# A change to a kernel

A Trainium2 kernel in Tile. Each change is traced through the code before it is run; then its result is given, and at the end why.

## The inputs

From the reference program:

~~~python
D_MODEL = 1024
BATCH = 1
SEQ = 2048
DEPTH = 1
CONV_WIDTH = D_MODEL
CONV_K = 3
N_Q_HEADS = 16
N_KV_HEADS = 4
HEAD_DIM = 64
ATTN_WIDTH = N_Q_HEADS * HEAD_DIM
KV_WIDTH = N_KV_HEADS * HEAD_DIM
WINDOW = 128
BLOCK = 128
N_BRANCHES = 2
EPS = 1e-6
NEG_INF = -1e30
IN_SIZES = (CONV_WIDTH, CONV_WIDTH, CONV_WIDTH, CONV_WIDTH,
            ATTN_WIDTH, KV_WIDTH, KV_WIDTH, ATTN_WIDTH,
            N_BRANCHES * D_MODEL)
IN_COLS = sum(IN_SIZES)
SPLIT_POINTS = tuple(int(c) for c in np.cumsum(IN_SIZES)[:-1])
kernel_name = "hybrid_shortconv_swa_sink_gated_block"
_drawn_inputs = setup_inputs
def setup_inputs(seed: int = 0) -> dict:
    key = jax.random.key(seed)
    ks = jax.random.split(key, 12)
    f32 = jnp.float32
    x = jax.random.normal(ks[0], (BATCH, SEQ, D_MODEL), f32)
    norm_g = 1.0 + 0.05 * jax.random.normal(ks[1], (DEPTH, D_MODEL), f32)
    w_in = jax.random.normal(ks[2], (DEPTH, D_MODEL, IN_COLS), f32) * D_MODEL ** -0.5
    conv_w = jax.random.normal(ks[3], (DEPTH, CONV_K, CONV_WIDTH), f32) * CONV_K ** -0.5
    q_norm_g = 1.0 + 0.05 * jax.random.normal(ks[4], (DEPTH, HEAD_DIM), f32)
    k_norm_g = 1.0 + 0.05 * jax.random.normal(ks[5], (DEPTH, HEAD_DIM), f32)
    sinks = 0.5 * jax.random.normal(ks[6], (DEPTH, N_Q_HEADS), f32)
    w_conv_out = jax.random.normal(ks[7], (DEPTH, CONV_WIDTH, D_MODEL), f32) * CONV_WIDTH ** -0.5
    w_attn_out = jax.random.normal(ks[8], (DEPTH, ATTN_WIDTH, D_MODEL), f32) * ATTN_WIDTH ** -0.5
    gate_b = 0.02 * jax.random.normal(ks[9], (DEPTH, N_BRANCHES * D_MODEL), f32)
    w_out = jax.random.normal(ks[10], (DEPTH, D_MODEL, D_MODEL), f32) * D_MODEL ** -0.5
    return {"x": x, "norm_g": norm_g, "w_in": w_in, "conv_w": conv_w,
            "q_norm_g": q_norm_g, "k_norm_g": k_norm_g, "sinks": sinks,
            "w_conv_out": w_conv_out, "w_attn_out": w_attn_out,
            "gate_b": gate_b, "w_out": w_out}
def setup_inputs(seed=0):
    import zlib
    import numpy as np
    out = dict(_drawn_inputs(seed))
    spreads = {}
    factors = {'q_norm_g': 8.0, 'k_norm_g': 8.0, 'sinks': 200.0, 'gate_b': 8.0}
    for name, (base, spread) in spreads.items():
        noise = np.random.default_rng([zlib.crc32(name.encode()), seed]).standard_normal(out[name].shape)
        drawn = base * np.exp(spread * noise) if base else spread * noise
        out[name] = __import__('jax').numpy.asarray(drawn.astype(out[name].dtype))
    for name, factor in factors.items():
        out[name] = (out[name] * factor).astype(out[name].dtype)
    return out
~~~

## The kernel

This version passes the check below. Parts that the changes do not touch are left out, as marked.

~~~python
from contextlib import ExitStack
import concourse.bass as bass
import concourse.tile as tile
from concourse import mybir
from concourse.masks import make_identity
from concourse._compat import with_exitstack
F32 = mybir.dt.float32
F32R = mybir.dt.float32r
I32 = mybir.dt.int32
AF = mybir.ActivationFunctionType
ALU = mybir.AluOpType
AX = mybir.AxisListType
P = 128
D = 1024
KC = D // P
T = 1024
H = 512
HB = H // P
NB = T // P
NH = 16
NKV = 4
G = NH // NKV
HD = 64
UC = 256
KP = KC // 2
# ... lines 26 to 32 left out
KV_BIG, W_FROM = 2, 10
W_LOADS = 0
KV_ORDER = 0
N_TAP, N_B = 3 * KC, 2 * KC
C_B, C_Q, C_K = N_TAP, N_TAP + N_B, N_TAP + N_B + 1
C_G = C_K + 1
C_S = C_G + KC
NC = C_S + NKV * 4
COL_V, COL_B, COL_C, COL_Z = 0, 1024, 2048, 3072
COL_Q, COL_K, COL_VV, COL_ZA = 4096, 5120, 5376, 5632
COL_GA, COL_GB = 6656, 7680
LH, UH = slice(0, HD), slice(HD, P)
QUADS = [slice(32 * k, 32 * k + 32) for k in range(4)]
# ... lines 46 to 51 stand in the diff
def block_kernel(
    ctx: ExitStack,
    tc: tile.TileContext,
    x: bass.AP,
# ... lines 56 to 72 stand in the diff
    rawpool = ctx.enter_context(tc.tile_pool(name="rawpool", bufs=2))
    big = ctx.enter_context(tc.tile_pool(name="big", bufs=19))
    upool = ctx.enter_context(tc.tile_pool(name="upool", bufs=2))
    small = ctx.enter_context(tc.tile_pool(name="small", bufs=12))
    ps_x = ctx.enter_context(tc.tile_pool(name="ps_x", bufs=2, space=bass.MemoryType.PSUM))
    ps_y = ctx.enter_context(tc.tile_pool(name="ps_y", bufs=1, space=bass.MemoryType.PSUM))
    ps_s = ctx.enter_context(tc.tile_pool(name="ps_s", bufs=1, space=bass.MemoryType.PSUM))
    ps_m = ctx.enter_context(tc.tile_pool(name="ps_m", bufs=3, space=bass.MemoryType.PSUM))
    dram = ctx.enter_context(tc.tile_pool(name="dram", bufs=1, space=bass.MemoryType.DRAM))
    def slot(shape, dt, name):
        return big.tile(shape, dt, tag="big", name=name)
    def optile(name, shape=(P, 2, H), dt=F32R):
        return oppool.tile(list(shape), dt, tag="op", name=name)
    def bank(name):
        return ps_x.tile([P, H], F32, tag="x", name=name)
    def mbank(name):
        return ps_m.tile([P, HB, P], F32, tag="m", name=name)
    ET = mybir.EngineType
    ctx.enter_context(tc.manual_schedule(
        engines={ET.PE, ET.Activation, ET.DVE, ET.Pool, ET.SP}))
    q2d = [[dram.tile([P, 2 * NB, 2, 2, HD], F32, name=f"q2d{t}_{j}") for j in range(NKV)]
           for t in range(NT)]
    kd = [dram.tile([NKV, P, 2, T], F32, name=f"kd{t}") for t in range(NT)]
    vd = dram.tile([NKV, HD, S // HD + 2, P], F32, name="vd")
# ... lines 97 to 102 stand in the diff
        return slice(q * H, (q + 1) * H)
    cols = consts.tile([P, NC], F32, name="cols")
    nc.scalar.dma_start(cols, consts_in)
    zero = slot([P, H], F32R, "zero")
    zf = zero.bitcast(F32)
    nc.vector.memset(zf, 0.0)
    seen = small.tile([P, 1], F32, tag="sx", bufs=4, name="seen")
# ... lines 110 to 112 left out
    ones = slot([P, P], F32, "ones")
    nc.gpsimd.memset(ones, 1.0)
    mask_f = slot([P, 2, HD], F32, "mask_f")
# ... lines 116 to 125 left out
    nsink_r = consts.tile([P, NKV, 2, 2], F32, name="nsink_r")
    gqk = consts.tile([P, 1], F32, name="gqk")
    hbias = consts.tile([P, 2 * KC], F32, name="hbias")
    def zero_prev():
        for j in range(NKV):
            nc.gpsimd.dma_start(vd[j, :, 0:2].rearrange("k n d -> k (n d)"), zf[LH, 0 : 2 * P])
# ... lines 132 to 139 left out
    def tap(i, c):
        return cols[:, i * KC + c : i * KC + c + 1]
    halo = consts.tile([P, KC, 2], F32, name="halo")
    class Woven:
# ... lines 144 to 150 left out
        def chain(self, *steps):
            left = list(steps)
            def step():
                left.pop(0)()
            self.steps.extend([step] * len(steps))
# ... lines 156 to 170 left out
    def rsqrt(a, n, name, src, scale, then):
# ... lines 172 to 174 left out
        steps = [
            lambda: ts(out=a, in0=src, scalar1=scale, scalar2=EPS, op0=ALU.mult, op1=ALU.add),
            lambda: ts(out=t.bitcast(I32), in0=a.bitcast(I32), scalar1=1, scalar2=None,
                       op0=ALU.logical_shift_right),
            lambda: ts(out=r.bitcast(I32), in0=t.bitcast(I32), scalar1=-1, scalar2=RSQRT_MAGIC,
                       op0=ALU.mult, op1=ALU.add)]
        for _ in range(3):
            steps += [
                lambda: nc.vector.tensor_tensor(out=t, in0=r, in1=r, op=ALU.mult),
                lambda: stt(out=t, in0=t, scalar=-0.5, in1=a, op0=ALU.mult, op1=ALU.mult),
                lambda: stt(out=r, in0=t, scalar=1.5, in1=r, op0=ALU.add, op1=ALU.mult)]
        return vec.chain(*steps, lambda: then(r))
    def split(hi, lo, src):
        nc.scalar.copy(hi, src)
        return vec.tensor_tensor(out=lo, in0=src, in1=hi.bitcast(F32), op=ALU.subtract)
    def add(o, a, b, eng=None):
        return (eng or vec).tensor_tensor(out=o, in0=a, in1=b, op=ALU.add)
    def sub(o, a, b, eng=None):
        return (eng or vec).tensor_tensor(out=o, in0=a, in1=b, op=ALU.subtract)
    def mul(o, a, b, eng=None):
        return (eng or vec).tensor_tensor(out=o, in0=a, in1=b, op=ALU.mult)
    plan, raws, ready, used, todo = [], {}, [], [0], []
    WRING, RAWS = 8, 4
# ... lines 198 to 214 stand in the diff
        n, h = divmod(i, 2)
        kind, srcs, key = plan[n]
        if n not in raw_of:
            raw_of[n] = rawpool.tile(
                [P, 2, 2, H], F32, tag="raw", name="w" + "_".join(str(i) for i in key) + "_raw")
        both = raw_of[n]
        if kind == "R":
            raw = both[:, h]
            for p in range(2):
                nc.sync.dma_start(raw[:, p], srcs[(2 * h + p) * P : (2 * h + p + 1) * P])
                for c in FIRST_X.get((i, p), ()):
# ... lines 226 to 234 stand in the diff
            w, c0 = srcs
            nc.sync.dma_start(raw, w[c0 // UC, h].rearrange("r (j c) -> r j c", c=UC))
        raws[i] = raw
        rawlive[0] += 1
    def ahead_loads():
        n = todo[0][0] if todo else len(ready)
        while len(raws) < min(2 * len(plan), 2 * n + 4) and rawlive[0] < RAWS:
            load_half()
    def wpair(name):
        return [wpool.tile([P, KP * UC], F32R, tag="w", name=f"{name}{i}") for i in "hl"]
    def pieces_of(n):
        kind, srcs, key = plan[n]
        name = "w" + "_".join(str(i) for i in key)
        w = {}
        def two(hi, lo, src):
            return (lambda: nc.scalar.copy(hi, src),
                    lambda: vec.tensor_tensor(
                        out=lo, in0=src, in1=hi.bitcast(F32), op=ALU.subtract))
        if kind == "R":
            return w, []
        if kind in "SP":
            def pair(h, m1, m2, nm):
                hi, lo = (v.rearrange("p (i j c) -> p i j c", i=2, c=P) for v in wpair(f"{name}_{nm}"))
                for i, m in enumerate((m1, m2)):
                    w[m] = (hi[:, i], lo[:, i])
                raw = raws[2 * n]
                return two(hi, lo, raw[:, h] if summed else raw[:, :, h])
            summed = []
            if kind == "P":
                return w, [(2, 2 * h, lambda h=h: pair(h, (h, 0), (h, 1), f"p{h}")) for h in range(2)]
            def single():
                hl = wpool.tile([P, 2, KP, P], F32R, tag="w", name=f"{name}_d")
                w[4] = (hl[:, 0], hl[:, 1])
                return two(hl[:, 0], hl[:, 1], raws[2 * n + 1][:, 1, 1])
# ... lines 269 to 276 stand in the diff
                return (lambda: None, f)
            def of_sums(*args):
                summed[0]()
                return pair(*args)
            return w, [(2, 0, lambda: pair(0, 1, 2, "a")), (1, 0, single), (0, 0, sums),
                       (2, 0, lambda: of_sums(0, 6, 5, "s")), (2, 2, lambda: of_sums(1, 3, 7, "t"))]
        def part(p):
            hi, lo = (v.rearrange("p (j c) -> p j c", c=UC) for v in wpair(f"{name}_{p}"))
            w[p] = (hi, lo)
            return two(hi, lo, raws[2 * n + p])
        return w, [(2, 0, lambda: part(0)), (2, 2, lambda: part(1))]
    def open_prep():
        n = len(ready)
        if n >= len(plan):
            return False
        w, pieces = pieces_of(n)
        ready.append(w)
        todo.extend((n, i) + p for i, p in enumerate(pieces))
        return True
    def piece():
# ... lines 297 to 299 left out
        need = [2 * n + i] if plan[n][0] in "TP" else [2 * n, 2 * n + 1][: 1 + min(i, 1)]
# ... lines 301 to 306 left out
    def force(n, m):
        while m not in ready[n]:
            ab = piece()
            assert ab is not None, (plan[n], m, live)
            for f in ab:
                f()
    def unit(key):
        n = used[0]
        assert plan[n][2] == key, (plan[n][2], key)
        while len(ready) <= n:
            open_prep()
        used[0] += 1
        return n
    Y = ps_y.tile([P, H], F32, tag="y", name="Y")
# ... lines 321 to 323 left out
    def product(ps, u, n, ops, start):
        force(u, n)
        hi, lo = ready[u][n]
        for j in range(KP):
            b = ops[n][j]
            for i, (w, m) in enumerate(((hi, 0), (hi, 1), (lo, 0))):
                nc.tensor.matmul(
                    ps, lhsT=w[:, j, :], rhs=b[:, m, :],
                    start=start and j == 0 and i == 0, stop=j == KP - 1 and i == 2,
# ... lines 333 to 338 left out
    def sunit(key, ops, fin, two=False):
        u = unit(key)
        nm = "_".join(str(i) for i in key)
        xb = bank(f"X{nm}")
        product(xb, u, 1, ops, True)
        nc.scalar.copy(Y, xb)
        yield
        if two:
            product(xb, u, 2, ops, False)
            fin(0, 0, xb)
            yield
        vb = bank(f"V{nm}")
        product(vb, u, 5, ops, True)
        s5 = spare(f"s5{nm}")
        nc.scalar.copy(s5, vb)
        yield
        product(Y, u, 6, ops, False)
        add(vb, s5, Y)
        yield
        if not two:
            product(xb, u, 2, ops, False)
            fin(0, 0, xb)
            yield
        product(Y, u, 7, ops, False)
        fin(1, 1, (Y, s5))
        yield
        product(vb, u, 3, ops, False)
        fin(0, 1, vb)
        yield
        product(Y, u, 4, ops, False)
        fin(1, 0, Y)
        yield
    def qunit(key, ops, fin):
        u = unit(key)
        nm = "_".join(str(i) for i in key)
        for q in range(2):
            for i in range(2):
                ps = bank(f"Q{nm}_{i}_{q}")
                for p in range(2):
                    force(u, (i, p))
                    hi, lo = ready[u][i, p]
                    for j in range(KP):
                        b = ops[B_AT[p, q]][j]
                        for k, (w, m) in enumerate(((hi, 0), (hi, 1), (lo, 0))):
                            nc.tensor.matmul(
                                ps, lhsT=w[:, j, :], rhs=b[:, m, :],
                                start=p == 0 and j == 0 and k == 0, stop=p == 1 and j == KP - 1 and k == 2)
                    if p:
                        fin(i, q, ps)
                        live[0] -= 2 * q
                    yield
    def kv_by_token(places, banks):
        for blocks, chunks, last in places:
            for c in chunks:
                hi, lo = ready[c // 4][c // 2 % 2]
# ... lines 394 to 418 left out
    def x_load(t, b, eng):
        xt = optile(f"x{t}_{b}", (P, D), F32)
# ... lines 421 to 423 left out
    def x_square(xt, ss, i, junk=None):
# ... lines 425 to 444 left out
    def op_split(t, m, j, src, ops):
        o = new_op(f"h{t}", m, j, ops)
        split(o[:, 0], o[:, 1], src)
# ... lines 448 to 452 left out
    def third(c, st):
        raw = st["raw"]
        sub(raw[c - 1, 1], raw[c, 1], raw[c - 1, 1])
    def norm_r(t, c, st):
        x_norm(st["raw"][c, 1], c, st["rb"][1])
    def first_sum(j, st):
        raw = st["raw"]
        sub(raw[2 * j, 0], raw[2 * j, 1], raw[2 * j, 0])
    def second_sum(j, st):
        raw = st["raw"]
        sub(raw[2 * j, 0], raw[2 * j + 1, 1], raw[2 * j, 0])
    def last_sum(j, st, to=None):
        raw = st["raw"]
        o = st.setdefault("t4", {})[j] = raw[2 * j, 0] if to is None else to
        sub(o, raw[2 * j + 1, 0], raw[2 * j, 0])
    def form(t, m, j, st):
        raw = st["raw"]
        src = {8: (0, 1), 1: (0, 0), 2: (1, 0), 3: (1, 1), 5: (0, 0), 6: (0, 0), 7: (0, 1)}.get(m)
        op_split(t, m, j, raw[2 * j + src[0], src[1]] if src else st["t4"][j], st["ops"])
    tick = [0]
    at = {}
    def put(n, f):
        at.setdefault(max(n, tick[0] + 1), []).append(f)
    def run(gen):
        while True:
            tick[0] += 1
            if next(gen, gen) is gen:
                tick[0] -= 1
                return
            ahead_loads()
            hi, lo = (piece() if tick[0] >= W_FROM else None) or (None, None)
            if hi:
                hi()
            fs = at.pop(tick[0], [])
            for f in fs[:3]:
                f()
            if lo:
                lo()
            for f in fs[3:]:
                f()
            vec.some(WOVEN)
# ... lines 494 to 499 left out
    class KV:
# ... lines 501 to 517 left out
        def values(self, n):
            rooted[n // 2]()
            for b in (2 * n, 2 * n + 1):
                v = slot([P, NKV, 2, HD], F32R, f"v0_{b}")
                src = self.banks[b][:, UC:].rearrange("p (j d) -> p j d", d=HD)
# ... lines 523 to 546 left out
    def k_out(t, i, q, pt):
        nm = f"k{t}_{i}_{q}"
        hi, lo = slot([P, H], F32R, f"{nm}_h"), slot([P, H], F32R, f"{nm}_l")
# ... lines 550 to 559 left out
    def head_reduce(sq, ss, n):
        vec.tensor_reduce(
            out=ss[:, n * 8 : (n + 1) * 8], in_=sq.rearrange("p (h d) -> p h d", d=HD), axis=AX.X, op=ALU.add)
# ... lines 563 to 566 left out
    def squares_sum(a, name):
        got = small.tile([P, 32], F32, tag="sm", name=f"{name}_g")
        both = small.tile([P, 32], F32, tag="sm", name=f"{name}_b")
        av = a.rearrange("p (m s) -> p s m", s=2)
        for k in range(4):
            nc.scalar.copy(got[QUADS[k]], av[QUADS[k ^ 1], k % 2])
        return both, [
            lambda k=k: nc.vector.tensor_tensor(
                out=both[QUADS[k]], in0=av[QUADS[k], k % 2], in1=got[QUADS[k]], op=ALU.add)
            for k in range(4)]
    def fin_q(t, j):
# ... lines 578 to 580 left out
        def fin(i, q, val):
            nm = f"q{t}_{j}_{i}_{q}"
            qt = slot([P, H], F32, f"{nm}_t")
            into(qt, val)
            wait = QWAIT if (t, j) == (0, 0) else 0
            if wait:
                put(tick[0] + wait, lambda: parts(i, q, qt))
            else:
                parts(i, q, qt)
            def sums():
                if by_pe:
                    pt = turn4(qt, f"pt{nm}")
                else:
                    pt = mbank(f"pt{nm}")
                    vec.transpose(out=pt.rearrange("p b q -> p (b q)"), in_=qt)
                sq = head_square(pt, nm)
                put(tick[0] + 1, lambda: reduce(sq))
            def reduce(sq):
                if by_pe:
                    head_reduce(sq, ss, 2 * i + q)
                else:
                    n = 2 * i + q
                    vec.tensor_reduce(
                        out=ss[:, n * 16 : (n + 1) * 16], in_=sq.rearrange("p (h d) -> p h d", d=32),
                        axis=AX.X, op=ALU.add)
                left[0] -= 1
                if left[0] == 0:
                    put(tick[0] + 1, rms)
            put(tick[0] + 1 + (wait if by_pe else TURN_WAIT), sums)
        def parts(i, q, qt):
            nm = f"q{t}_{j}_{i}_{q}"
            hi, lo = slot([P, H], F32R, f"{nm}_h"), slot([P, H], F32R, f"{nm}_l")
            nc.scalar.activation(out=hi, in_=qt, func=AF.Copy, scale=gqk)
# ... lines 614 to 621 stand in the diff
            if by_pe:
                head_rms(ss, f"q{t}_{j}", by_query)
            else:
                both, adds = squares_sum(ss, f"q{t}_{j}")
                vec.chain(*adds)
                head_rms(both, f"q{t}_{j}", by_query)
        def by_query(r):
# ... lines 629 to 638 left out
        return fin
    def fin_k(t):
        ss = small.tile([P, 32], F32, tag="ss", bufs=3, name=f"kss{t}")
        nats = {}
        def fin(i, q, val):
            nm = f"k{t}_{i}_{q}"
            kt = slot([P, H], F32, f"{nm}_t")
            into(kt, val)
            def sums():
                pt = turn4(kt, f"pt{nm}")
                nat = slot([P, H], F32, f"{nm}_n")
                nc.scalar.copy(nat, pt.rearrange("p b q -> p (b q)"))
                sq = head_square(pt, nm)
                put(tick[0] + 1, lambda: reduce(nat, sq))
            def reduce(nat, sq):
                nats[i, q] = nat
                head_reduce(sq, ss, 2 * i + q)
                if len(nats) == 4:
                    put(tick[0] + 1, rms)
            put(tick[0] + 1, sums)
        def rms():
            head_rms(ss, f"k{t}", scaled)
        def scaled(r):
            for n, (i, q) in enumerate(nats):
# ... lines 663 to 665 left out
                put(tick[0] + 3 + 2 * n, lambda i=i, q=q: back(i, q))
        def back(i, q):
            k_out(t, i, q, turn4(nats[i, q], f"pbk{t}_{i}_{q}"))
        return fin
    def fin_v(t):
        def fin(i, q, val):
            nm = f"v{t}_{i}_{q}"
            vt = slot([P, H], F32, f"{nm}_t")
            into(vt, val)
            def turn():
                pt = turn4(vt, f"pt{nm}")
                hb = (t * NB + q * HB + 1) * 2
                for e in range(2):
                    v = slot([P, HB, 2, HD], F32R, f"{nm}_{e}")
                    split(v[:, :, 0], v[:, :, 1], pt[:, :, HALVES[e]])
                    for n, half in enumerate(HALVES):
                        to = vd[2 * i + e, :, hb : hb + 2 * HB].rearrange(
# ... lines 683 to 690 left out
    def att_load(t, j, b):
        nm = f"{t}_{j}_{b}"
        gb = t * NB + b
# ... lines 694 to 706 left out
        for kt, k0, to, n in blocks:
# ... lines 708 to 712 left out
    def att_load_v(t, j, b):
# ... lines 714 to 716 left out
        src = vd[j, :, hb : hb + 4].rearrange("k n d -> k (n d)")
        nc.sync.dma_start(v4[UH], src)
        pairs = src[:, 0 : 2 * P].unsqueeze(1).to_broadcast([HD, 2, 2 * P])
        (rows, _, cols_) = pairs.ap
# ... lines 721 to 747 left out
        st = small.tile([P, 6, G], F32, tag="st", name=f"st{nm}")
# ... lines 749 to 756 left out
        sg, st, rv = got
# ... lines 758 to 765 left out
        p, st = got
# ... lines 767 to 777 left out
    def att_back(t, j, b, fd):
        x = slot([P, G, P], F32, f"x{t}_{j}_{b}")
        src = fd.rearrange("(a r) (b x) -> b r a x", a=4, b=4)
# ... lines 781 to 832 left out
    def fin_cv(t, k, ys):
# ... lines 834 to 836 left out
        def fin(i, q, val):
# ... lines 838 to 865 left out
    def fin_b(t, j, ys):
        def fin(i, q, val):
# ... lines 868 to 873 left out
    def fin_g(t, w, j):
        def fin(i, q, val):
            k = 2 * j + i
            th = slot([P, H], F32, f"th{t}_{w}_{k}_{q}")
# ... lines 878 to 887 left out
    def fin_z(t, j, src, nm, use):
        other = {}
        def load():
            for i, q in ((0, 0), (1, 1), (0, 1), (1, 0)):
                o = slot([P, H], F32, f"{nm}in{t}_{j}_{i}_{q}")
                nc.sync.dma_start(o, src[2 * j + i, :, hs(q)])
                other[i, q] = o
        def fin(i, q, val):
# ... lines 896 to 909 left out
        return fin, load
    def split_op(src, name):
        o = optile(name)
        split(o[:, 0], o[:, 1], src)
        return o
    YA_CHUNKS = (0, 2, 4, 6, 1, 3, 5, 7)
    def mm_t(ps, u, half, opt, q, last):
        cs = slice(half * P, (half + 1) * P)
        for n, k in enumerate(YA_CHUNKS):
            j, p = divmod(k, 2)
            force(u, p)
            hi, lo = ready[u][p]
            o = opt[k, q]
            for i, (w, m) in enumerate(((hi, 0), (hi, 1), (lo, 0))):
                nc.tensor.matmul(
                    ps, lhsT=w[:, j, cs], rhs=o[:, m, :],
                    start=n == 0 and i == 0, stop=n == KC - 1 and i == 2)
            if n == KP - 1:
# ... lines 928 to 930 left out
    def quarters(order):
        return [(hf, q) for q in order for hf in range(2)]
    def branch(t, key, j, opt, fin, order):
        u = unit((key, t, j))
        for n, (hf, q) in enumerate(quarters(order)):
            ps = bank(f"{key}{t}_{j}_{hf}_{q}")
            yield from mm_t(ps, u, hf, opt, q, n == 3)
            fin(2 * j + hf, q, ps)
            yield
    def load(src, k, q, name):
        tl = slot([P, H], F32, name)
        nc.sync.dma_start(tl, src[k, :, hs(q)])
        return tl
    def yb_first(t, ops, fin):
        u = unit(("yb", t, 0))
        order = [[(i, q, n, k) for n, k in enumerate((0, 2, 4, 1, 3, 5, 6, 7))]
                 for q in (1, 0) for i in range(2)]
        order = order[0][:6] + order[1][:6] + order[0][6:] + order[1][6:] + order[2] + order[3]
        banks = {}
        for s, (i, q, n, k) in enumerate(order):
            if n == 0:
                banks[i, q] = (mbank(f"yb{t}_{i}_{q}").rearrange("p b q -> p (b q)") if i
                               else bank(f"yb{t}_{i}_{q}"))
            j, p = divmod(k, 2)
            force(u, (i, p))
            hi, lo = ready[u][i, p]
            b = ops[B_AT[p, q]][j]
            for m, (w, l) in enumerate(((hi, 0), (hi, 1), (lo, 0))):
                nc.tensor.matmul(
                    banks[i, q], lhsT=w[:, j, :], rhs=b[:, l, :],
                    start=n == 0 and m == 0, stop=n == KC - 1 and m == 2,
                    skip_group_check=True)
            if n == KC - 1:
                fin(i, q, banks[i, q])
# ... lines 965 to 978 stand in the diff
                y, s5 = val
                add(s5, y, s5)
# ... lines 981 to 988 stand in the diff
            pair = upool.tile([P, 2 * H + 2], F32, tag="u", name=f"tha{t}_{j}_{n}")
            for i, (hf, q) in enumerate(quarters(order)[2 * n : 2 * n + 2]):
                k = 2 * j + hf
                th[k, q] = pair[:, hs(i)]
                nc.sync.dma_start(th[k, q], gd[t][0][k, :, hs(q)])
        def fin(k, q, ps):
            m = th[k, q]
            vec.scalar_tensor_tensor(
                out=m, in0=m, scalar=1.0, in1=ps, op0=ALU.add, op1=ALU.mult)
            nc.gpsimd.dma_start(mt[t][k, :, hs(q)], m, accum_op=ALU.add)
        return branch(t, "ya", j, opt, fin, order), get
    def fin_o(n):
# ... lines 1001 to 1008 stand in the diff
            xr = xrs[i, q]
            vec.scalar_tensor_tensor(
# ... lines 1011 to 1073 stand in the diff
    st = x_state(0)
    raw, ops, xs = st["raw"], st["ops"], st["x"]
    xts, plain_ops = {}, {}
    FIRST_X = {(0, 0): (1,), (0, 1): (2, 3), (1, 0): (4,), (1, 1): (5,), (2, 0): (6,), (2, 1): (7,)}
    def xt_load(c, q):
        if c not in xts:
            xts[c] = optile(f"xt{c}", (P, T), F32)
        h = raw[c, q] = xts[c][:, hs(q)]
        nc.sync.dma_start(h, xt2[c * P : (c + 1) * P, hs(q)])
# ... lines 1083 to 1085 left out
    for _ in range(WARM):
# ... lines 1087 to 1096 left out
    for n in range(KC // 2):
        u, h = divmod(n, 2)
        if n < KP - KV_BIG:
            live[0] += 2
            w = [[v[:, p * H : (p + 1) * H] for p in range(2)] for v in wpair(f"wkv{n}")]
        else:
            w = [[slot([P, H], F32R, f"wkv{n}_{p}{i}") for p in range(2)] for i in "hl"]
# ... lines 1104 to 1119 left out
    for c in range(KC):
# ... lines 1121 to 1240 left out
    def attention(t, places):
        for r, n in enumerate(places):
            j, b = divmod(r, NB)
            got = {}
            def step(k, f, got=got):
# ... lines 1246 to 1260 left out
    def next_tile(t, n0):
        st = x_state(t)
        raw, ops, xs = st["raw"], st["ops"], st["x"]
        def ld(b):
            xs[b] = x_load(t, b, nc.scalar)
# ... lines 1266 to 1289 left out
        for c in range(KC):
            put(n0 + 6 + c // 2, lambda c=c: raw_load(t, 0, c, st))
            put(n0 + 11 + c // 2, lambda c=c: norm_l(t, c, st))
            put(n0 + (13 if c % 2 == 0 else 18) + c // 2, lambda c=c: raw_load(t, 1, c, st))
        for j in range(KP):
            put(n0 + 16 + j, lambda j=j: form(t, 1, j, st))
            put(n0 + 18 + j, lambda j=j: norm_r(t, 2 * j, st))
            put(n0 + 19 + j, lambda j=j: first_sum(j, st))
            put(n0 + 20 + j, lambda j=j: form(t, 5, j, st))
            put(n0 + 22 + j, lambda j=j: norm_r(t, 2 * j + 1, st))
            put(n0 + 23 + j, lambda j=j: third(2 * j + 1, st))
            put(n0 + 23 + j, lambda j=j: second_sum(j, st))
            put(n0 + 25 + j, lambda j=j: form(t, 6, j, st))
            put(n0 + 28 + j, lambda j=j: form(t, 2, j, st))
            put(n0 + 30 + j, lambda j=j: form(t, 7, j, st))
            put(n0 + 25 + j, lambda j=j: last_sum(j, st))
            put(n0 + 32 + j // 2, lambda j=j: form(t, 3, j, st))
            put(n0 + 34 + j // 2, lambda j=j: form(t, 4, j, st))
    tick0 = 0
    for t in range(NT):
        ops = state[t]["ops"]
        ys, yc, opa = {}, {}, {}
        att = {"raw": {}, "ops": {}}
# ... lines 1313 to 1322 left out
        if t > 0:
            run(sunit(("k", t), ops, fin_k(t)))
            run(sunit(("v", t), ops, fin_v(t)))
        firsts = [(("ga", t, j), fin_g(t, 0, j)) for j in range(EARLY[t])]
        firsts += [(("q", t, j), fin_q(t, j)) for j in range(NKV)]
        for n, (key, fin) in enumerate(firsts):
            run((qunit if t == n == 0 else sunit)(key, ops, fin))
        for k in range(KC):
            run(sunit(("cv", t, k), ops, fin_cv(t, k, ys)))
            if k % 2:
                run(sunit(("b", t, k // 2), ops, fin_b(t, k // 2, ys)))
        for w, key in enumerate(("ga", "gb")):
            for j in range(0 if w else EARLY[t], NJ):
                run(sunit((key, t, j), ops, fin_g(t, w, j)))
        def use_o(k, q, o):
            nc.sync.dma_start(ocd[t][k, :, hs(q)], o)
        def ca(m, j):
            form(f"c{t}", m, j, att)
        def use_y(k, q, y):
            att["raw"][k, q] = y
            if k >= KC - 2:
                ca(B_AT[k % 2, q], k // 2)
# ... lines 1345 to 1351 stand in the diff
                a0 = tick[0]
                for i, (m, j) in enumerate([(m, j) for m in (8, 1, 3, 2) for j in range(KP - 1)]):
                    put(a0 + (1, 1, 2, 2, 3, 3, 3, 3, 4, 6, 6, 7)[i], lambda m=m, j=j: ca(m, j))
                for j in range(KP):
                    put(a0 + (3, 6, 9, 9)[j], lambda j=j: first_sum(j, att))
                    put(a0 + (10, 11, 16, 13)[j], lambda j=j: third(2 * j + 1, att))
                    put(a0 + (10, 10, 11, 13)[j], lambda j=j: ca(5, j))
                    put(a0 + (10, 12, 12, 15)[j], lambda j=j: second_sum(j, att))
                    put(a0 + (11, 15, 16, 16)[j], lambda j=j: ca(6, j))
                    put(a0 + (16, 16, 17, 18)[j], lambda j=j: last_sum(j, att))
                    put(a0 + (15, 17, 18, 18)[j], lambda j=j: ca(7, j))
                    put(a0 + (19, 18, 20, 18)[j], lambda j=j: ca(4, j))
# ... lines 1364 to 1395 stand in the diff
    def by_chunk(a):
        return a.reshape(-1, P).T
    def twice(a):
        return np.concatenate([a.reshape(HD, 1)] * 2)
    def branch(a):
        return a.reshape(KP, 2, P, -1, UC).transpose(3, 1, 2, 0, 4).reshape(-1, 2, P, KP * UC)
# ... lines 1402 to 1412 stand in the diff
    from concourse.bass_utils import run_bass_kernel_spmd as _run
    nc = _bacc.Bacc(
        "TRN2", target_bir_lowering=False, num_devices=1, dynamic_dma_scratch_size=4096)
    arrays, args = {}, []
    for name, a in _layout(_np, **{k: _np.asarray(v) for k, v in inputs.items()}).items():
        a = _np.ascontiguousarray(a)
        arrays[f"in_{name}"] = a
        args.append(nc.dram_tensor(f"in_{name}", a.shape, mybir.dt.from_np(a.dtype), kind="ExternalInput").ap())
    args.append(nc.dram_tensor("out_0", arrays["in_x"].shape, F32, kind="ExternalOutput").ap())
# ... lines 1422 to 1425 left out
~~~

## The check

Each version is built for the chip and then run in the instruction-level simulator with its race detector on. The run must end, and the outputs must be finite and agree with the reference within bounds. A version can fail by a data race, a semaphore race, a deadlock, NaN or inf, wrong values, a read of memory that it has not written, or a refusal by the build. The simulator fills memory that was never written with NaN and refuses most reads of bytes that still belong to an earlier tile. Tile gives a tile its slot at its first write; tiles of one tag take their slots in the order in which the code first writes them, while other ready work may be reordered; a deadlock over slots is found when the kernel is built.

## Change 1, to the kernel above

~~~diff
--- before.py
+++ after.py
@@ -46,6 +46,22 @@
 PE_TURNS = ((0, 0), (0, 1))
 TURN_WAIT = 3
 EARLY = (1, 0)
+CSUM_AT = (5, 8, 11, 14)
+CONV_AT = (2, 2, 3, 3, 4, 4, 5, 5, 6, 6, 7, 7, 8, 8, 9, 9, 10, 10, 11, 11, 12, 12, 13, 13, 15, 15, 16, 16, 18, 18, 19, 19)
+WO_AT = (29, 29, 30, 30, 31, 31, 32, 32)
+WO_FORM_AT = (2, 2, 3, 3, 4, 4, 5, 5, 6, 6, 7, 7, 5, 6, 7, 8, 8, 8, 9, 9, 10, 10, 11, 11, 11, 11, 12, 12,
+              13, 13, 14, 14, 13, 14, 15, 15, 16, 16, 17, 17, 15, 16, 16, 17, 18, 18, 19, 19)
+DMA_SUMS = ("cv", "b", "ga", "gb", "z")
+VECTOR_SUMS = (("cv", 0, 0), ("cv", 1, 0), ("ga", 0, 0))
+COLS_OF = {
+    "k": (COL_K, UC, P), "v": (COL_VV, UC, P), "q": (COL_Q, UC, P), "cv": (COL_C, P, COL_V - COL_C),
+    "b": (COL_B, UC, P), "ga": (COL_GA, UC, P), "gb": (COL_GB, UC, P), "z": (COL_Z, UC, P),
+    "za": (COL_ZA, UC, P), "yb": (0, UC, P), "ya": (0, UC, P)}
+UNITS = [(w, j) for w, n in (
+    ("k", 1), ("v", 1), ("q", NKV), ("cv", KC), ("b", KC // 2), ("ga", KC // 2), ("gb", KC // 2),
+    ("z", KC // 2), ("za", KC // 2), ("yb", KC // 2), ("ya", KC // 2)) for j in range(n)]
+def unit_index(key):
+    return UNITS.index((key[0], key[2] if len(key) > 2 else 0))
 V_, F_, B_, X_, L_, O_, S_ = 4, 2, 4, 9, 10, 13, 15
 HALVES = (LH, UH)
 @with_exitstack
@@ -56,17 +72,16 @@
     xt: bass.AP,
     consts_in: bass.AP,
     wkv: bass.AP,
-    w_in: bass.AP,
+    w_units: bass.AP,
     w_conv_out: bass.AP,
-    w_attn_out: bass.AP,
     w_out: bass.AP,
     out: bass.AP,
 ):
     nc = tc.nc
     S = x.shape[1]
     NT = S // T
-    x2, out2, xt2, w_in2 = x[0], out[0], xt, w_in
-    w_co, w_ao, w_o = w_conv_out, w_attn_out, w_out[0]
+    x2, out2, xt2 = x[0], out[0], xt
+    w_co, w_o = w_conv_out, w_out[0]
     consts = ctx.enter_context(tc.tile_pool(name="consts", bufs=1))
     oppool = ctx.enter_context(tc.tile_pool(name="oppool", bufs=28))
     wpool = ctx.enter_context(tc.tile_pool(name="wpool", bufs=8))
@@ -97,6 +112,7 @@
     od = [dram.tile([KC, P, T], F32, name=f"od{t}") for t in range(NT)]
     ocd = [dram.tile([KC, P, T], F32, name=f"ocd{t}") for t in range(NT)]
     yd = [dram.tile([KC, P, T], F32, name=f"yd{t}") for t in range(NT)]
+    csd = [dram.tile([4, KP, P, H], F32, name=f"csd{t}") for t in range(NT)]
     mt = [dram.tile([KC, P, T], F32, name=f"mt{t}") for t in range(NT)]
     gd = [[dram.tile([KC, P, T], F32, name=f"gd{t}_{i}") for i in range(2)] for t in range(NT)]
     def hs(q):
@@ -198,17 +214,23 @@
     ADDED = 2
     live, rawlive = [0], [0]
     raw_of, summed_in = {}, set()
+    def by_dma(key):
+        return key[0] in DMA_SUMS and key not in VECTOR_SUMS
     def block_of(n, h, k):
         kind, srcs, key = plan[n]
         w, c0 = srcs[h]
         if key[0] == "o":
             return w[:, :, c0 : c0 + P].rearrange("(j p) r c -> r p j c", p=2)[:, k]
-        return w[c0 // P].rearrange("r (p j c) -> r p j c", p=2, c=P)[:, k]
+        return w_units[unit_index(key)].rearrange("r (k h j c) -> r k h j c", k=2, h=2, c=P)[:, k, h]
     def added(n):
         if n not in summed_in:
             summed_in.add(n)
             raw = raws[2 * n + 1]
-            nc.gpsimd.dma_start(raw[:, 0, 1], block_of(n, 1, 1), accum_op=ALU.add)
+            if by_dma(plan[n][2]):
+                nc.gpsimd.dma_start(raw[:, 0, 1], block_of(n, 1, 1), accum_op=ALU.add)
+            else:
+                return (lambda: add(raw[:, 0, 1], raw[:, 0, 1], raw[:, 1, 1]),)
+        return ()
     def load_half(i=None):
         if i is None:
             i = next(k for k in range(2 * len(plan)) if k not in raws)
@@ -226,9 +248,12 @@
                     xt_load(c, 0)
         elif kind in "SP":
             raw = both.rearrange("p k h (j c) -> p k h j c", c=P)
-            for k in range(2) if key[0] == "o" else (slice(0, 2),):
-                nc.sync.dma_start(raw[:, k, h], block_of(n, h, k))
-            if kind == "S" and h:
+            if key[0] == "o":
+                for k in range(2):
+                    nc.sync.dma_start(raw[:, k, h], block_of(n, h, k))
+            elif not h:
+                nc.sync.dma_start(both.rearrange("p k h x -> p (k h x)"), w_units[unit_index(key)])
+            if kind == "S" and h and by_dma(key):
                 put(tick[0] + ADDED, lambda: added(n))
         else:
             raw = both[:, h].rearrange("p k (j c) -> p (k j) c", c=UC)
@@ -269,8 +294,8 @@
             def sums():
                 raw = raws[2 * n]
                 def f():
-                    added(n)
                     summed.append(vec.chain(
+                        *added(n),
                         lambda: sub(raw[:, 0, 0], raw[:, 0, 1], raw[:, 0, 0]),
                         lambda: sub(raw[:, 1, 1], raw[:, 1, 1], raw[:, 0, 0]),
                         lambda: sub(raw[:, 1, 0], raw[:, 1, 0], raw[:, 0, 0])))
@@ -614,8 +639,8 @@
             vec.scalar_tensor_tensor(
                 out=lo, in0=qt, scalar=gqk, in1=hi.bitcast(F32), op0=ALU.mult, op1=ALU.subtract)
             for e in range(2):
-                for half, src, eng in ((LH, hi, nc.gpsimd), (UH, lo, nc.sync)):
-                    eng.dma_start(
+                for half, src in ((LH, hi), (UH, lo)):
+                    nc.gpsimd.dma_start(
                         q2d[t][j][half, q * 2 * HB : (q + 1) * 2 * HB, i, e, :],
                         src[HALVES[e]].bitcast(F32).rearrange("p (b x) -> p b x", x=HD))
         def rms():
@@ -965,14 +990,17 @@
                 live[0] -= 2 * (1 - q)
             if s % KP == KP - 1:
                 yield
-    def yb_unit(t, j, ops):
+    def y_unit(t, w, j, ops):
         th = {}
-        order = ((0, 1), (1, 1), (0, 0), (1, 0)) if j == 0 else ((0, 0), (1, 1), (0, 1), (1, 0))
+        order = ((0, 0), (1, 1), (0, 1), (1, 0))
+        if j == 0:
+            order = ((0, 1), (1, 1), (0, 0), (1, 0)) if w else ((0, 0), (1, 0), (0, 1), (1, 1))
+        key = ("yb" if w else "ya", t, j)
         def get(n):
-            pair = upool.tile([P, 2 * H + 2], F32, tag="u", name=f"thb{t}_{j}_{n}")
+            pair = upool.tile([P, 2 * H + 2], F32, tag="u", name=f"th{w}{t}_{j}_{n}")
             for e, (i, q) in enumerate(order[2 * n : 2 * n + 2]):
                 th[i, q] = pair[:, hs(e)]
-                nc.sync.dma_start(th[i, q], gd[t][1][2 * j + i, :, hs(q)])
+                nc.sync.dma_start(th[i, q], gd[t][w][2 * j + i, :, hs(q)])
         def fin(i, q, val):
             m = th[i, q]
             if isinstance(val, tuple):
@@ -981,8 +1009,14 @@
                 val = s5
             vec.scalar_tensor_tensor(
                 out=m, in0=m, scalar=1.0, in1=val, op0=ALU.add, op1=ALU.mult)
-            nc.sync.dma_start(mt[t][2 * j + i, :, hs(q)], m)
-        return yb_first(t, ops, fin) if j == 0 else sunit(("yb", t, j), ops, fin), get
+            to = mt[t][2 * j + i, :, hs(q)]
+            if w:
+                nc.sync.dma_start(to, m)
+            else:
+                nc.gpsimd.dma_start(to, m, accum_op=ALU.add)
+        if j:
+            return sunit(key, ops, fin), get
+        return (yb_first(t, ops, fin) if w else qunit(key, ops, fin)), get
     def ya_unit(t, j, opt, order):
         th = {}
         def get(n):
@@ -1001,8 +1035,16 @@
         xrs = {}
         def rows_of(i):
             return slice((2 * n + i) * P, (2 * n + i + 1) * P)
+        two = {}
         def get(i, q):
-            xr = xrs[i, q] = slot([P, H], F32, f"xr{n}_{i}_{q}")
+            if n < 2:
+                k = q if n == 0 else int((i, q) in ((0, 1), (1, 0)))
+                if k not in two:
+                    two[k] = upool.tile([P, 2 * H + 2], F32, tag="u", name=f"xr{n}_{k}")
+                xr = two[k][:, hs(i)]
+            else:
+                xr = slot([P, H], F32, f"xr{n}_{i}_{q}")
+            xrs[i, q] = xr
             nc.sync.dma_start(xr, x2[rows_of(i), hs(q)])
         def fin(i, q, val):
             o = plain(val, f"o{n}_{i}_{q}")
@@ -1011,63 +1053,62 @@
                 out=xr, in0=o, scalar=0.5, in1=xr, op0=ALU.mult, op1=ALU.add)
             nc.sync.dma_start(out2[rows_of(i), hs(q)], xr)
         return fin, get
-    def wo_side(n0, st):
-        raw = st["raw"]
-        def ld(c):
+    def wo_side(n0, n1, st):
+        def ld(c, q):
+            h = st["raw"][c, q] = slot([P, H], F32, f"wo_{c}_{q}")
+            nc.sync.dma_start(h, w_o[c * P : (c + 1) * P, hs(q)])
+        for c in range(KC):
             for q in range(2):
-                h = raw[c, q] = slot([P, H], F32, f"wo_{c}_{q}")
-                nc.scalar.dma_start(h, w_o[c * P : (c + 1) * P, hs(q)])
-        def sums(j):
-            a, b = 2 * j, 2 * j + 1
-            sub(raw[a, 1], raw[b, 1], raw[a, 1])
-            sub(raw[a, 0], raw[b, 1], raw[a, 0])
-        for j in range(KP):
-            for i in range(2):
-                put(n0 + 2 * j + i, lambda c=2 * j + i: ld(c))
-            put(n0 + 6 + 2 * j, lambda j=j: form(2, 1, j, st))
-            put(n0 + 7 + 2 * j, lambda j=j: sub(raw[2 * j, 0], raw[2 * j, 1], raw[2 * j, 0]))
-            put(n0 + 8 + 2 * j, lambda j=j: form(2, 5, j, st))
-            put(n0 + 9 + 2 * j, lambda j=j: sums(j))
-            put(n0 + 17 + j, lambda j=j: form(2, 6, j, st))
-            put(n0 + 28 + j, lambda j=j: form(2, 2, j, st))
-            put(n0 + 30 + j, lambda j=j: form(2, 7, j, st))
-            put(n0 + 22 + j, lambda j=j: last_sum(j, st))
-            put(n0 + 32 + j // 2, lambda j=j: form(2, 3, j, st))
-            put(n0 + 34 + j // 2, lambda j=j: form(2, 4, j, st))
+                put(n0 + WO_AT[c], lambda c=c, q=q: ld(c, q))
+        got = iter(WO_FORM_AT)
+        for m in (1, 2, 8, first_sum, 3, 5, second_sum, 6, lambda j, st: third(2 * j + 1, st), 7, last_sum, 4):
+            for j in range(KP):
+                n = n1 + next(got)
+                if callable(m):
+                    put(n, lambda j=j, m=m: m(j, st))
+                else:
+                    put(n, lambda j=j, m=m: form("wo", m, j, st))
     NJ = KC // 2
     for t in range(NT):
         def s(key, *srcs):
             plan.append(("S", srcs, key))
-        def at_(key, c0):
-            s(key, (w_in2, c0), (w_in2, c0 + P))
+        def at_(key):
+            s(key, (None, 0), (None, P))
         if t == 0:
             for i in range(2):
                 plan.append(("R", wkv[i * H : (i + 1) * H], ("kv", i)))
         else:
-            at_(("k", t), COL_K)
-            at_(("v", t), COL_VV)
+            at_(("k", t))
+            at_(("v", t))
         for j in range(EARLY[t]):
-            at_(("ga", t, j), COL_GA + j * UC)
+            at_(("ga", t, j))
         for j in range(NKV):
-            at_(("q", t, j), COL_Q + j * UC)
+            at_(("q", t, j))
         if t == 0:
             plan[2] = ("P",) + plan[2][1:]
         for k in range(KC):
-            s(("cv", t, k), (w_in2, COL_C + k * P), (w_in2, COL_V + k * P))
+            at_(("cv", t, k))
             if k % 2:
-                at_(("b", t, k // 2), COL_B + (k // 2) * UC)
-        for key, c0 in (("ga", COL_GA), ("gb", COL_GB), ("z", COL_Z), ("za", COL_ZA)):
+                at_(("b", t, k // 2))
+        for key in ("ga", "gb", "z", "za"):
             for j in range(EARLY[t] if key == "ga" else 0, NJ):
-                at_((key, t, j), c0 + j * UC)
+                at_((key, t, j))
         for j in range(NJ):
-            s(("yb", t, j), (w_ao, j * UC), (w_ao, j * UC + P))
+            at_(("yb", t, j))
             if j == 0:
                 plan[-1] = ("P",) + plan[-1][1:]
         for j in range(NJ):
-            plan.append(("T", (w_co, j * UC), ("ya", t, j)))
+            if t + 1 < NT:
+                plan.append(("T", (w_co, j * UC), ("ya", t, j)))
+            else:
+                at_(("ya", t, j))
+                if j == 0:
+                    plan[-1] = ("P",) + plan[-1][1:]
     for n in range(S // P // 2):
         t, c0 = divmod(2 * n * P, T)
         s(("o", n), (mt[t], c0), (mt[t], c0 + P))
+        if n == 0:
+            plan[-1] = ("P",) + plan[-1][1:]
     state = {}
     def x_state(t):
         return state.setdefault(t, {"raw": {}, "ops": {}, "x": {}, "ss": {}})
@@ -1345,7 +1386,25 @@
         zs = [("z", j) + fin_z(t, j, yd[t], "z", use_o) for j in range(NJ)]
         zs += [("za", j) + fin_z(t, j, od[t], "za", use_y) for j in range(NJ)]
         zs[0][3]()
+        def csum(n, j):
+            raw, to = {}, csd[t]
+            def ld():
+                for i in range(2):
+                    for q in range(2):
+                        o = raw[i, q] = slot([P, H], F32, f"cr{t}_{j}_{i}_{q}")
+                        nc.sync.dma_start(o, ocd[t][2 * j + i, :, hs(q)])
+            def out(m, a, b, c):
+                sub(a, b, c)
+                nc.sync.dma_start(to[m, j], a)
+            put(n, ld)
+            put(n + 2, lambda: out(0, raw[0, 0], raw[0, 1], raw[0, 0]))
+            put(n + 3, lambda: out(1, raw[0, 1], raw[1, 1], raw[0, 1]))
+            put(n + 4, lambda: out(2, raw[1, 1], raw[1, 1], raw[0, 0]))
+            put(n + 5, lambda: out(3, raw[1, 0], raw[1, 0], raw[1, 1]))
         for n, (key, j, fin, _) in enumerate(zs):
+            if n == len(zs) - 1 and t + 1 == NT:
+                for i in range(NJ):
+                    csum(tick[0] + CSUM_AT[i], i)
             if n + 1 < len(zs):
                 put(tick[0] + 4, zs[n + 1][3])
             else:
@@ -1364,32 +1423,47 @@
             run(sunit((key, t, j), ops, fin))
         n0 = tick[0]
         n1 = n0 + KC + 7 * (NJ - 2)
-        for n, (k, q) in enumerate((k, q) for q in range(2) for k in YA_CHUNKS):
-            def oc_load(k=k, q=q):
-                yc[k, q] = load(ocd[t], k, q, f"ocr{t}_{k}_{q}")
-            def oc_form(k=k, q=q):
-                opa[k, q] = split_op(yc[k, q], f"opa{t}_{k}_{q}")
-            put(n1 - 11 + n, oc_load)
-            put(n1 + 2 + n // 2, oc_form)
-        rest = [yb_unit(t, j, att["ops"]) for j in range(NJ)]
-        rest += [ya_unit(t, j, opa, (0, 1)) for j in range(NJ)]
+        conv = {"raw": {}, "ops": {}}
+        def conv_op(n, m, j):
+            src = {8: (0, 1), 1: (0, 0), 2: (1, 0), 3: (1, 1)}.get(m)
+            got = slot([P, H], F32, f"oc{t}_{m}_{j}")
+            if src:
+                nc.sync.dma_start(got, ocd[t][2 * j + src[0], :, hs(src[1])])
+            else:
+                nc.sync.dma_start(got, csd[t][(5, 7, 6, 4).index(m), j])
+            put(n, lambda: op_split(f"y{t}", m, j, got, conv["ops"]))
+        if t + 1 < NT:
+            for n, (k, q) in enumerate((k, q) for q in range(2) for k in YA_CHUNKS):
+                def oc_load(k=k, q=q):
+                    yc[k, q] = load(ocd[t], k, q, f"ocr{t}_{k}_{q}")
+                def oc_form(k=k, q=q):
+                    opa[k, q] = split_op(yc[k, q], f"opa{t}_{k}_{q}")
+                put(n1 - 11 + n, oc_load)
+                put(n1 + 2 + n // 2, oc_form)
+        else:
+            for i, (m, j) in enumerate((m, j) for m in (1, 2, 8, 3, 5, 6, 7, 4) for j in range(KP)):
+                n = n1 + CONV_AT[i]
+                put(n - 3, lambda n=n, m=m, j=j: conv_op(n, m, j))
+            wo_side(n0 + 13, n0 + 2 * KC + 7 * (2 * NJ - 3), x_state(NT))
+        rest = [y_unit(t, 1, j, att["ops"]) for j in range(NJ)]
+        if t + 1 < NT:
+            rest += [ya_unit(t, j, opa, (0, 1)) for j in range(NJ)]
+        else:
+            rest += [y_unit(t, 0, j, conv["ops"]) for j in range(NJ)]
         rest[0][1](0)
         for n, (gen, get) in enumerate(rest):
-            put(tick[0] + (1 if 0 < n < NJ else 1), lambda get=get: get(1))
+            put(tick[0] + 1, lambda get=get: get(1))
             if n + 1 < len(rest):
-                put(tick[0] + (7 if n < NJ else 5), lambda n=n: rest[n + 1][1](0))
-            if n == NJ:
-                if t + 1 < NT:
-                    next_tile(t + 1, tick[0] + 1)
-                else:
-                    wo_side(tick[0] + 1, x_state(NT))
+                put(tick[0] + (7 if n < NJ or t + 1 == NT and n > NJ else 5), lambda n=n: rest[n + 1][1](0))
+            if n == NJ and t + 1 < NT:
+                next_tile(t + 1, tick[0] + 1)
             run(gen)
         tick0 = tick[0]
     fins = [fin_o(n) for n in range(S // P // 2)]
     for n, (fin, get) in enumerate(fins):
-        for i, iq in enumerate(((0, 0), (1, 1), (0, 1), (1, 0))):
+        for i, iq in enumerate(((0, 0), (1, 1), (0, 1), (1, 0)) if n else ((0, 0), (1, 0), (0, 1), (1, 1))):
             put(tick[0] + 1 + i, lambda iq=iq, get=get: get(*iq))
-        run(sunit(("o", n), state[NT]["ops"], fin))
+        run((sunit if n else qunit)(("o", n), state[NT]["ops"], fin))
     assert not at, sorted(at)
 def _layout(np, x, norm_g, w_in, conv_w, q_norm_g, k_norm_g, sinks, w_conv_out, w_attn_out, gate_b,
             w_out):
@@ -1402,11 +1476,15 @@
     s = sinks.reshape(NKV, 1, 2, 2).transpose(3, 0, 1, 2)
     s = np.broadcast_to(s[:, None], (2, HD, NKV, 2, 2)).reshape(P, NKV * 4)
     cols = [by_chunk(conv_w), by_chunk(gate_b), twice(q_norm_g), twice(k_norm_g), by_chunk(norm_g), s]
-    def units(a):
-        return a.reshape(KP, 2, P, -1, P).transpose(3, 2, 1, 0, 4).reshape(-1, P, KC * P)
+    def unit(w, j):
+        c0, step, to = COLS_OF[w]
+        a = {"yb": w_attn_out, "ya": w_conv_out}.get(w, w_in)
+        a = a.reshape(KP, 2, P, -1)
+        ab = [a[..., c0 + j * step + h * to :][..., :P] for h in range(2)]
+        return np.stack(ab).transpose(3, 2, 0, 1, 4).reshape(P, 2 * KC * P)
     return {"x": x, "xt": x[0].T, "consts": np.concatenate(cols, axis=1),
             "wkv": w_in[0, :, COL_K:COL_ZA],
-            "w_in": units(w_in), "w_conv_out": branch(w_conv_out), "w_attn_out": units(w_attn_out), "w_out": w_out}
+            "w_units": np.stack([unit(w, j) for w, j in UNITS]), "w_conv_out": branch(w_conv_out), "w_out": w_out}
 def kernel(**inputs):
     import numpy as _np
     import concourse.bacc as _bacc
~~~

### Trace

1. Hunks in order.
   - Constants: `CSUM_AT`, `CONV_AT`, `WO_AT`, `WO_FORM_AT`, `UNITS`, `COLS_OF`.
   - Arguments: `w_units` replaces `w_in` and `w_attn_out`.
   - DRAM: new tile `csd`.
   - `added`: becomes a Pool DMA or a vector add.
   - `load_half`: one DMA fills the whole raw tile (`rawpool`, 2 slots).
   - `sums`: splices `*added(n)` into its chain.
   - `q2d`: the low half moves from `nc.sync` to `nc.gpsimd`.
   - `y_unit`: serves yb and the last ya (`upool`, 2 slots).
   - `fin_o.get`: `upool` for n < 2.
   - `wo_side`: new ticks.
   - Plan: ya of the last tile becomes S/P, and o 0 becomes P.
   - `csum`: loads four `big` slots per j, subtracts, and stores to `csd`.
   - `conv_op`: reads `ocd`/`csd` into `big`, then forms operands in `oppool`.
   - Host: packs `w_units`.

2. Host layout. `unit` reshapes to (4,2,128,cols), stacks h in front, and `transpose(3, 2, 0, 1, 4)` gives r,k,h,j,c: 2*2*4*128 = 2048 = `2 * KC * P`. The raw tile is [P,2,2,512], flattened "p (k h x)", in the same order. For cv, h=1 gives 2048+128j-2048 = 128j, the V columns. `unit_index` takes key[2], or 0 for k and v. The layout closes.

3. Vector sums. Does `add(raw[:, 0, 1], raw[:, 0, 1], raw[:, 1, 1])` see both blocks? The single DMA at h=0 wrote both, and the o unit writes them with its k loop at h=1. Piece `single` only reads `raw[:, 1, 1]`. The add leads the chain in front of the three subs. For DMA sums `added` has already run or runs there, and returns `()`. It closes.

4. ya 0 as `qunit`. Its fins go (0,0),(1,0),(0,1),(1,1), the order given for w=0, j=0. They fall in its ticks 2, 4, 6 and 8. The next `get(0)` is put at tick 5, after the first pair's last use at 4. Later sunits use theirs at 4,5 and 6,7, with `get(0)` at 7. The two `upool` slots suffice here. `mt` is written by yb and then accumulated by Pool on a tracked DRAM tile.

5. Operand slots, 28. The last yb unit runs at n1+1..n1+7, using 1,5,6,2,7,3,4 and freeing four per tick. `CONV_AT` forms m=1 at n1+2,3, m=2 at 4,5 and m=8 at 6,7, each after enough releases. m=4 at 18,19 follows the last use of m=8 at n1+14. ya 0 starts at n1+8 and reads 1, then 2, both formed by n1+5. `WO_FORM_AT` has 28+20 = 48 entries, and its sums follow the forms they overwrite: first_sum 5..8 after m=1 at 2,3; second_sum 11,12 after m=5 at 10,11; last_sum 15..17 after m=6 at 13,14. It closes.

6. `csum` arithmetic. `out(0)` is r01-r00 (m=5), `out(1)` r11-r01 (m=7), `out(2)` r11-m5 (m=6), `out(3)` r10-m6 (m=4). The index `(5,7,6,4).index(m)` agrees. `ocd` was written by the z units, and `csd` is complete by base+19, before `conv_op` reads it. The values close.

7. `csum` slots. Call the tick at the start of the last za unit a0. The same iteration executes `csum(tick[0] + CSUM_AT[i], i)` and `a0 = tick[0]`, so j=0 loads at a0+5 into four `big` slots out of `bufs=19`. What else is in `big` then? `use_y` keeps `att["raw"][k, q] = y` for k=0..5, both q: 12 tiles. `load()` of za 3 was put four ticks into the preceding unit and holds four `slot` inputs; by a0+5 two fins have run, so each of the four is an input or its y.

8. Could those y tiles be outside `big`? The body of `fin_z` is left out, so capacity decides. During za 3 `oppool` holds x operands 1..7 times four = 28, which is full; the first `ca` forms at a0+1 wait for product 1. `wpool` carries weights and `rawpool` raw weights. `upool` has two slots, and `rest[0][1](0)` and `get(1)` need both at a0+7 and a0+8. Sixteen [P,512] fp32 tiles fit only in `big`. The unchanged branch's `oc_load` at n1-11 = n0+11 = a0+18 also waits until these tiles start to leave.

9. When is the first of the 16 released? raw[2j,0] lasts to `ca(4)` at 18..20. raw[2j,1] lasts to `ca(7)` at 15..18. raw[2j+1,0] lasts to last_sum at 16..18. raw[2j+1,1] is read by third at (10,11,16,13) and second_sum at (10,12,12,15). The earliest is raw[1,1], at a0+10. Nothing is freed earlier.

10. Hand run. At a0+5: 16 live, at most 3 free even with no temporaries. The loads for (0,0), (0,1) and (1,0) take them, and `(1, 1)` waits on SP. At a0+7 `out(0)` has both its operands. At a0+8 `out(1, raw[0, 1], raw[1, 1], raw[0, 1])` needs the fourth load. No csum tile has left: raw00 is read again at a0+9 and raw10 at a0+10. So the vector queue cannot pass a0+8. The release needs third(1) and second_sum(0), vector subtractions placed at a0+10 behind it. `manual_schedule` names DVE and SP, and the Trainium skill gives VectorE as strict FIFO, so third cannot pass `out(1)`.

11. Does another tile relieve it? `zero`, `ones` or a sigmoid temporary in `big` would only raise the count. csum j=1 at a0+8 wants four more, making it worse. The loop is SP load → slot of raw[1,1] → third at a0+10 → `out(1)` at a0+8 → SP load.

12. Remaining places. The `q2d` move keeps dtype and shape, and Pool DMAs of fp32 to fp32 are legal. `fin_o.get` for n=0 keys by q, matching the qunit order; for n=1 k=1 for (0,1),(1,0), the sunit pairs. `WO_AT` starts its 16 loads at n0+13+29 = n0+42, after most conv sources are gone. No fault is seen there.

13. Weighing. Layout, values and `oppool` close. The slot cycle in `big` from `CSUM_AT` starting at 5 follows from printed ticks and does not depend on timing; its one soft spot is where the left-out `fin_z` puts y, which capacity leaves only to `big`. The forecast is a slot deadlock, found when the kernel is built.

Verdict before the run: it deadlocks (chance of passing: 32 in 100).

### Result

The version deadlocked.

~~~text
DeadlockException: Deadlock detected!
Tile cr1_0_1_0_15566 (needed by I-15567, InstDMACopy from kernel.py::1395) is waiting for a slot of tag 'big' of pool 'big' (bufs=19); all of that tag's slots are held by cr1_0_0_0_15562, cr1_0_0_1_15564, zain1_0_0_0_14984, zain1_0_0_1_14988, zain1_0_1_0_14990, zain1_0_1_1_14986, zain1_1_0_0_15120, zain1_1_0_1_15124, zain1_1_1_0_15126, zain1_1_1_1_15122, zain1_2_0_0_15252, zain1_2_0_1_15256, zain1_2_1_0_15258, zain1_2_1_1_15254, zain1_3_0_0_15384, zain1_3_0_1_15388, zain1_3_1_0_15390, zain1_3_1_1_15386, zas1_7_1_15558.
If the tiles on a line above must be live at the same time, raise bufs= for their tag or give some of them another tag.
  line 1500, in kernel: with tile.TileContext(nc) as tc:
~~~

## Trying a fix

Steps 9 and 10 found this fault: sixteen `zain1` tiles, two `cr1_0` loads and `zas1_7_1` fill `bufs=19`, so already the third load, `cr1_0_1_0`, waits. `CSUM_AT` must start after those tiles drain (first at a0+10, most from a0+15) and end before `csd` is read.

~~~diff
--- before.py
+++ after.py
@@ -47,5 +47,5 @@
 TURN_WAIT = 3
 EARLY = (1, 0)
-CSUM_AT = (5, 8, 11, 14)
+CSUM_AT = (17, 20, 23, 26)
 CONV_AT = (2, 2, 3, 3, 4, 4, 5, 5, 6, 6, 7, 7, 8, 8, 9, 9, 10, 10, 11, 11, 12, 12, 13, 13, 15, 15, 16, 16, 18, 18, 19, 19)
 WO_AT = (29, 29, 30, 30, 31, 31, 32, 32)
~~~

By a0+16 seven of the sixteen y tiles have their last use, so nine remain and four loads fit in 19; all are done at a0+20. The last group stores by a0+31, before `conv_op` first reads `csd` at a0+36. From a0+28 conv loads overlap the last groups, at most about sixteen tiles. The left-out temporaries in `big` and later parts of the change, unreached by this build, remain the risk. Chance of passing: 77 in 100.

The patched version passed the check.

The run confirms that the 19 `big` slots suffice once `csum` starts at a0+17; the whole kernel then passes in the simulator, though the patched version was not run on a chip. The patch cures the fault and drops no part of the change. It gives up the overlap of the sums with the last za unit and narrows their lead over `conv_op`. The peak of about sixteen tiles rests partly on left-out temporaries and was not measured.

## Why change 1 failed

The deciding rule is the check's own: a tile gets its slot at its first write, so that write needs a free slot of its tag, and tiles of one tag are first written in code order. Before the change no `csum` loads existed. In the printed lines, the first extra loads into `big` after the za inputs were those of `oc_load`, at `n1 - 11`, which is a0+18, when most za tiles had had their last use.

On a chip. The build stops while the instructions are being ordered, so no program exists and nothing reaches a chip.

The trace in hindsight. Steps 7 to 10 decided it, and the run settles the doubt in step 8, which rested on the left-out body of `fin_z` and a capacity argument: the za tiles are in `big`. Step 10 is false here: "The loads for (0,0), (0,1) and (1,0) take them, and `(1, 1)` waits on SP." A temporary held the nineteenth slot, so two loads were served, the load for (1,0) waited, and (1,1) was queued behind it. The cycle through `out(1)` is unchanged. Step 11 had said that a temporary would only raise the count. Why that temporary was not released is in left-out lines. The patched version supports step 6, since the sums still reach `csd` before it is read, and step 12, since no second fault showed.

To carry over. When a change schedules new loads into a shared slot tag, count the long-lived tiles of that tag at that tick, temporaries included. Then check whether an instruction that must free a slot for the new load sits behind a user of that load on an in-order queue.
